# Regrouped gMLP spatial gating: one matmul and one fused vector instruction per group over all eight blocks, in four PSUM banks

A Trainium2 kernel in raw Bass, reviewed for correctness before it was run.

## The reference

~~~python
import math
import jax, jax.numpy as jnp
from jax import lax
import numpy as np
D_MODEL = 1024
BATCH = 1
SEQ = 1024
DEPTH = 1
CHUNK = 64
D_MIX = D_MODEL
W_GROUP = D_MIX // 4
GMLP_GROUPS = 4
GMLP_DG = W_GROUP // GMLP_GROUPS
GMLP_CHUNK = 128
DSA_HEADS = 4
DSA_HEAD_DIM = W_GROUP // DSA_HEADS
IDX_HEADS = 8
IDX_DIM = 32
DSA_TOPK = 256
DSA_QBLK = 128
POOL_GROUPS = 4
POOL_DG = W_GROUP // POOL_GROUPS
POOL_WINDOWS = (2, 4, 8, 16)
SWA_HEADS = 4
SWA_KV_HEADS = 2
SWA_HEAD_DIM = W_GROUP // SWA_HEADS
SWA_WINDOW = 128
REL_BUCKETS = 32
REL_MAX_DIST = 1024
D_FF = 2816
CONV_WIDTH = 3
EPS = 1e-6
NEG_INF = -1e30
IN_WIDTHS = (2 * W_GROUP,
             W_GROUP, W_GROUP, W_GROUP,
             IDX_HEADS * IDX_DIM, IDX_DIM, IDX_HEADS,
             W_GROUP,
             W_GROUP,
             SWA_KV_HEADS * SWA_HEAD_DIM,
             SWA_KV_HEADS * SWA_HEAD_DIM)
N_IN = (2 * W_GROUP + 3 * W_GROUP + IDX_HEADS * IDX_DIM + IDX_DIM + IDX_HEADS
        + W_GROUP + W_GROUP + 2 * SWA_KV_HEADS * SWA_HEAD_DIM)
kernel_name = "hybrid_parallel_mixer_streaming_encoder"
def _rms(x):
    xf = x.astype(jnp.float32)
    return (xf * lax.rsqrt(jnp.mean(xf * xf, axis=-1, keepdims=True) + EPS)).astype(x.dtype)
def rms_norm(x, g):
    return _rms(x) * g
def rel_bucket(rel):
    nb = REL_BUCKETS // 2
    max_exact = nb // 2
    ret = jnp.where(rel > 0, nb, 0)
    n = jnp.abs(rel)
    nf = jnp.maximum(n, 1).astype(jnp.float32)
    large = max_exact + (jnp.log(nf / max_exact) / math.log(REL_MAX_DIST / max_exact)
                         * (nb - max_exact)).astype(jnp.int32)
    large = jnp.minimum(large, nb - 1)
    return ret + jnp.where(n < max_exact, n, large)
def gmlp_mixer(z, ws, bs):
    bsz, seq = z.shape[:2]
    z = jax.nn.gelu(z)
    u, vv = z[..., :W_GROUP], z[..., W_GROUP:]
    vf = vv.reshape(bsz, seq, GMLP_GROUPS, GMLP_DG).astype(jnp.float32)
    mu = vf.mean(-1, keepdims=True)
    var = jnp.mean((vf - mu) ** 2, axis=-1, keepdims=True)
    vn = ((vf - mu) * lax.rsqrt(var + EPS)).astype(z.dtype)
    vn = vn.reshape(bsz, seq // GMLP_CHUNK, GMLP_CHUNK, GMLP_GROUPS, GMLP_DG)
    pos_chunk = jnp.arange(GMLP_CHUNK) // CHUNK
    mask = pos_chunk[:, None] >= pos_chunk[None, :]
    s = jnp.einsum('gij,bnjgd->bnigd', jnp.where(mask, ws, 0), vn) + bs.T[:, :, None]
    return u * s.reshape(bsz, seq, W_GROUP)
def dsa_mixer(q, k, v, qi, ki, wi, rel_tab):
    bsz, seq = q.shape[:2]
    topk = min(DSA_TOPK, seq // 4)
    nblk = seq // DSA_QBLK
    key_chunk = jnp.arange(seq) // CHUNK
    def to_blocks(a):
        return jnp.moveaxis(a.reshape(bsz, nblk, DSA_QBLK, *a.shape[2:]), 1, 0)
    def one_block(args):
        qi_b, wi_b, q_b, blk = args
        qpos = blk * DSA_QBLK + jnp.arange(DSA_QBLK)
        qchunk = qpos // CHUNK
        admissible = key_chunk[None, :] <= qchunk[:, None]
        dots = jnp.einsum('bqhd,bsd->bqhs', qi_b, ki).astype(jnp.float32) * (IDX_DIM ** -0.5)
        score = jnp.einsum('bqh,bqhs->bqs', wi_b.astype(jnp.float32) * (IDX_HEADS ** -0.5),
                           jax.nn.relu(dots))
        score = jnp.where(admissible[None], score, -jnp.inf)
        _, idx = lax.top_k(score, topk)
        valid = (idx // CHUNK) <= qchunk[None, :, None]
        k_sel = jax.vmap(lambda a, i: a[i])(k, idx)
        v_sel = jax.vmap(lambda a, i: a[i])(v, idx)
        bias = rel_tab[rel_bucket(idx - qpos[None, :, None])]
        logits = (jnp.einsum('bqhd,bqkhd->bqhk', q_b, k_sel).astype(jnp.float32)
                  * (DSA_HEAD_DIM ** -0.5) + jnp.moveaxis(bias, -1, 2).astype(jnp.float32))
        logits = jnp.where(valid[:, :, None, :], logits, NEG_INF)
        p = jax.nn.softmax(logits, axis=-1)
        return jnp.einsum('bqhk,bqkhd->bqhd', p.astype(v.dtype), v_sel)
    outs = lax.map(one_block, (to_blocks(qi), to_blocks(wi), to_blocks(q), jnp.arange(nblk)))
    return jnp.moveaxis(outs, 0, 1).reshape(bsz, seq, DSA_HEADS * DSA_HEAD_DIM)
def pool_mixer(z, w, scale):
    bsz, seq = z.shape[:2]
    zf = z.astype(jnp.float32)
    cs = jnp.cumsum(zf, axis=1)
    count = jnp.arange(1, seq + 1, dtype=jnp.float32)[:, None]
    outs = []
    for g, win in enumerate(POOL_WINDOWS):
        sl = slice(g * POOL_DG, (g + 1) * POOL_DG)
        c_g = cs[..., sl]
        lower = jnp.pad(c_g, ((0, 0), (win, 0), (0, 0)))[:, :seq]
        outs.append((c_g - lower) / jnp.minimum(count, win) - zf[..., sl])
    pooled = jnp.concatenate(outs, axis=-1).astype(z.dtype).reshape(bsz, seq, POOL_GROUPS, POOL_DG)
    y = jnp.einsum('bsgc,gcd->bsgd', pooled, w).reshape(bsz, seq, W_GROUP)
    return y * scale
def _shift_chunks(a, s):
    if s == 0:
        return a
    pad = [(0, 0)] * a.ndim
    pad[1] = (s, 0)
    return jnp.pad(a, pad)[:, :a.shape[1]]
def swa_mixer(q, k, v, sinks, rel_tab):
    bsz, seq = q.shape[:2]
    nc = seq // CHUNK
    nband = SWA_WINDOW // CHUNK
    gq = SWA_HEADS // SWA_KV_HEADS
    qc = q.reshape(bsz, nc, CHUNK, SWA_KV_HEADS, gq, SWA_HEAD_DIM)
    kc = k.reshape(bsz, nc, CHUNK, SWA_KV_HEADS, SWA_HEAD_DIM)
    vc = v.reshape(bsz, nc, CHUNK, SWA_KV_HEADS, SWA_HEAD_DIM)
    kb = jnp.concatenate([_shift_chunks(kc, s) for s in range(nband - 1, -1, -1)], axis=2)
    vb = jnp.concatenate([_shift_chunks(vc, s) for s in range(nband - 1, -1, -1)], axis=2)
    i = jnp.arange(CHUNK)[:, None]
    j = jnp.arange(nband * CHUNK)[None, :]
    rel = j - (nband - 1) * CHUNK - i
    bias = jnp.moveaxis(rel_tab[rel_bucket(rel)], -1, 0).reshape(
        SWA_KV_HEADS, gq, CHUNK, nband * CHUNK).astype(jnp.float32)
    logits = (jnp.einsum('bnqkgd,bnjkd->bnkgqj', qc, kb).astype(jnp.float32)
              * (SWA_HEAD_DIM ** -0.5) + bias)
    key_chunk = jnp.arange(nc)[:, None] - (nband - 1) + (jnp.arange(nband * CHUNK) // CHUNK)[None, :]
    logits = jnp.where((key_chunk >= 0)[None, :, None, None, None, :], logits, NEG_INF)
    sink = sinks.astype(jnp.float32).reshape(SWA_KV_HEADS, gq)[:, :, None, None]
    m = jnp.maximum(logits.max(-1, keepdims=True), sink)
    e = jnp.exp(logits - m)
    p = e / (e.sum(-1, keepdims=True) + jnp.exp(sink - m))
    out = jnp.einsum('bnkgqj,bnjkd->bnqkgd', p.astype(v.dtype), vb)
    return out.reshape(bsz, seq, SWA_HEADS * SWA_HEAD_DIM)
def conv_glu(h, w_up, conv_w, conv_b, w_down):
    a, gate = jnp.split(h @ w_up, 2, axis=-1)
    a = lax.conv_general_dilated(a, conv_w[:, None, :], window_strides=(1,),
                                 padding=((CONV_WIDTH - 1, 0),),
                                 dimension_numbers=('NWC', 'WIO', 'NWC'),
                                 feature_group_count=D_FF) + conv_b
    return (jax.nn.gelu(a) * gate) @ w_down
def setup_inputs(seed: int = 0) -> dict:
    key = jax.random.key(seed)
    ks = jax.random.split(key, 20)
    def nrm(k, shape, s):
        return jax.random.normal(k, shape, jnp.float32) * s
    return {
        "x": nrm(ks[0], (BATCH, SEQ, D_MODEL), 1.0),
        "c": nrm(ks[1], (BATCH, D_MODEL), 1.0),
        "w_ada": nrm(ks[2], (DEPTH, D_MODEL, 6 * D_MODEL), 0.5 * D_MODEL ** -0.5),
        "b_ada": nrm(ks[3], (DEPTH, 6 * D_MODEL), 0.01),
        "norm1_g": 1.0 + nrm(ks[4], (DEPTH, D_MODEL), 0.02),
        "norm2_g": 1.0 + nrm(ks[5], (DEPTH, D_MODEL), 0.02),
        "w_in": nrm(ks[6], (DEPTH, D_MODEL, N_IN), D_MODEL ** -0.5),
        "gmlp_ws": nrm(ks[7], (DEPTH, GMLP_GROUPS, GMLP_CHUNK, GMLP_CHUNK), GMLP_CHUNK ** -0.5),
        "gmlp_bs": 1.0 + nrm(ks[8], (DEPTH, GMLP_GROUPS, GMLP_CHUNK), 0.02),
        "pool_w": nrm(ks[9], (DEPTH, POOL_GROUPS, POOL_DG, POOL_DG), POOL_DG ** -0.5),
        "pool_scale": 0.5 + nrm(ks[10], (DEPTH, W_GROUP), 0.1),
        "swa_sinks": nrm(ks[11], (DEPTH, SWA_HEADS), 0.5),
        "rel_bias": nrm(ks[12], (REL_BUCKETS, DSA_HEADS + SWA_HEADS), 0.5),
        "mix_out_g": 1.0 + nrm(ks[13], (DEPTH, D_MIX), 0.02),
        "w_out": nrm(ks[14], (DEPTH, D_MIX, D_MODEL), D_MIX ** -0.5),
        "ffn_w_up": nrm(ks[15], (DEPTH, D_MODEL, 2 * D_FF), D_MODEL ** -0.5),
        "ffn_conv_w": nrm(ks[16], (DEPTH, CONV_WIDTH, D_FF), CONV_WIDTH ** -0.5),
        "ffn_conv_b": nrm(ks[17], (DEPTH, D_FF), 0.01),
        "ffn_w_down": nrm(ks[18], (DEPTH, D_FF, D_MODEL), D_FF ** -0.5),
        "final_g": 1.0 + nrm(ks[19], (D_MODEL,), 0.02),
    }
def reference(x, c, w_ada, b_ada, norm1_g, norm2_g, w_in, gmlp_ws, gmlp_bs, pool_w, pool_scale,
              swa_sinks, rel_bias, mix_out_g, w_out, ffn_w_up, ffn_conv_w, ffn_conv_b, ffn_w_down,
              final_g):
    bsz, seq, _ = x.shape
    offs = np.cumsum(IN_WIDTHS)[:-1].tolist()
    cond = jax.nn.silu(c)
    for l in range(DEPTH):
        mod = cond @ w_ada[l] + b_ada[l]
        sh1, sc1, g1, sh2, sc2, g2 = [m[:, None, :] for m in jnp.split(mod, 6, axis=-1)]
        h = rms_norm(x, norm1_g[l]) * (1.0 + sc1) + sh1
        z = h @ w_in[l]
        za, zq, zk, zv, zqi, zki, zwi, zc, zdq, zdk, zdv = jnp.split(z, offs, axis=-1)
        ya = gmlp_mixer(za, gmlp_ws[l], gmlp_bs[l])
        yb = dsa_mixer(zq.reshape(bsz, seq, DSA_HEADS, DSA_HEAD_DIM),
                       zk.reshape(bsz, seq, DSA_HEADS, DSA_HEAD_DIM),
                       zv.reshape(bsz, seq, DSA_HEADS, DSA_HEAD_DIM),
                       zqi.reshape(bsz, seq, IDX_HEADS, IDX_DIM), zki, zwi,
                       rel_bias[:, :DSA_HEADS])
        yc = pool_mixer(zc, pool_w[l], pool_scale[l])
        yd = swa_mixer(zdq.reshape(bsz, seq, SWA_HEADS, SWA_HEAD_DIM),
                       zdk.reshape(bsz, seq, SWA_KV_HEADS, SWA_HEAD_DIM),
                       zdv.reshape(bsz, seq, SWA_KV_HEADS, SWA_HEAD_DIM),
                       swa_sinks[l], rel_bias[:, DSA_HEADS:])
        y = _rms(jnp.stack([ya, yb, yc, yd], axis=2)).reshape(bsz, seq, D_MIX) * mix_out_g[l]
        x = x + g1 * (y @ w_out[l])
        h = rms_norm(x, norm2_g[l]) * (1.0 + sc2) + sh2
        x = x + g2 * conv_glu(h, ffn_w_up[l], ffn_conv_w[l], ffn_conv_b[l], ffn_w_down[l])
    return rms_norm(x, final_g)
_drawn_inputs = setup_inputs
def setup_inputs(seed=0):
    import zlib
    import numpy as np
    out = dict(_drawn_inputs(seed))
    spreads = {}
    factors = {'b_ada': 3.544,
     'norm1_g': 5.956,
     'norm2_g': 8.0,
     'gmlp_bs': 8.0,
     'swa_sinks': 8.0,
     'mix_out_g': 8.0,
     'ffn_conv_b': 8.0,
     'final_g': 2.83}
    for name, (base, spread) in spreads.items():
        noise = np.random.default_rng([zlib.crc32(name.encode()), seed]).standard_normal(out[name].shape)
        drawn = base * np.exp(spread * noise) if base else spread * noise
        out[name] = __import__('jax').numpy.asarray(drawn.astype(out[name].dtype))
    for name, factor in factors.items():
        out[name] = (out[name] * factor).astype(out[name].dtype)
    return out
~~~

## The kernel before

This version passed the check below.

Parts that the change does not touch are left out, as marked.

~~~python
from contextlib import ExitStack
import numpy as np
import concourse.bass as bass
from concourse import mybir
F32 = mybir.dt.float32
F32R = mybir.dt.float32r
ALU = mybir.AluOpType
ACT = mybir.ActivationFunctionType
AX = mybir.AxisListType.X
P = 128
D = 1024
S = 1024
KD = D // P
NBLK = S // P
HALF = 512
HB = HALF // P
W = 256
DFF = 2816
NF = DFF // P
GROUPS = (8, 8, 6)
EPS = 1e-6
NEG = -1e30
IDX_HEADS, IDX_DIM = 8, 32
HEADS, HD = 4, 64
TOPK = 256
ROUNDS = TOPK // 8
NO_KEY = -3.0e38
TAKEN = -3.4e38
TAKEN_BELOW = -3.2e38
U_QI, U_KIWI, U_Q, U_K, U_V, U_C, U_DQ, U_DK, U_DV, U_A = 0, 2, 3, 5, 7, 9, 11, 13, 14, 15
N_IN = 19
N_OUT = KD
N_FFN = 2 * NF + len(GROUPS) * KD
N_HALF = N_OUT + N_FFN
N_UNITS = N_IN + N_HALF
WI_COL = 32
TOP_BLOCKS = range(2, NBLK)
LATE_BLOCKS = range(HB, NBLK)
BASE = 16512
# ... lines 40 to 48 left out
def build(nc, a, out):
    with ExitStack() as ctx:
        def at(name, shape, offset):
            return nc.alloc_sbuf_tensor_at(name, shape, F32, offset=BASE + offset)
        def sem(name):
            return ctx.enter_context(nc.semaphore(name))
        RA, RB, RC, RD, RE, RG, RH = 0, 65536, 98304, 131072, 155648, 163840, 180736
        RM = RH + 24576
# ... lines 57 to 158 left out
        ps = ctx.enter_context(nc.psum_tensor("ps", [P, 8, 512], F32))
        def r(ap):
            return ap.bitcast(F32R)
        f_dram = nc.dram_tensor("f_dram", (8, S + P), F32, kind="Internal")
        bias_rows = bass.AP(tensor=f_dram, offset=0, ap=[[1, P], [S + P, HEADS], [1, S]])
        qi_dram = nc.dram_tensor("qi_dram", (2, IDX_HEADS, IDX_DIM, S), F32, kind="Internal")
        qk_dram = nc.dram_tensor("qk_dram", (2, 2 * HEADS, HD, S), F32, kind="Internal")
# ... lines 166 to 192 left out
        s_gt, s_ge = sem("s_gt"), sem("s_ge")
        s_lnv, s_lns, s_vn = sem("s_lnv"), sem("s_lns"), sem("s_vn")
        s_gs, s_gy = sem("s_gs"), sem("s_gy")
        s_pad, s_pl, s_pm, s_py = sem("s_pad"), sem("s_pl"), sem("s_pm"), sem("s_py")
        s_wl, s_wm, s_wx, s_wt, s_we, s_wo, s_wy = (sem(f"s_w_{x}") for x in "l m x t e o y".split())
        s_al, s_am, s_ax, s_at, s_ae, s_ao, s_ay = (sem(f"s_a_{x}") for x in "l m x t e o y".split())
        s_wk, s_lm, s_lp = sem("s_wk"), sem("s_lm"), sem("s_lp")
        s_bi, s_mk, s_bm, s_ar = sem("s_bi"), sem("s_mk"), sem("s_bm"), sem("s_ar")
        s_yq, s_yr, s_yn = sem("s_yq"), sem("s_yr"), sem("s_yn")
        s_x2, s_res = sem("s_x2"), sem("s_res")
        s_hin = sem("s_hin")
        s_cin, s_conv, s_gelu, s_act, s_ahi, s_alo, s_c1 = (
            sem(f"s_{x}") for x in "cin conv gelu act ahi alo c1".split())
        s_fo, s_out = sem("s_fo"), sem("s_out")
        s_vc, s_sc_, s_pc = sem("s_vchain"), sem("s_schain"), sem("s_pchain")
        DOTS = dot_chunks()
        chain = {}
        def link(eng, s, ins):
            chain[s.name] = chain.get(s.name, 0) + 1
            ins.then_inc(s, 1)
            eng.wait_ge(s, chain[s.name])
        def half_base(h):
            return N_IN + N_HALF * h
        def group_bases(h):
            n, f, res = half_base(h) + N_OUT, 0, []
            for g, nf in enumerate(GROUPS):
                res.append((g, nf, n, n + 2 * nf, f))
                n += 2 * nf + KD
                f += nf
            return res
        N_SEQ = N_IN + 2 * N_HALF
        def ada_tiles(chunk):
            return [2 * chunk, 2 * chunk + 1, KD + 2 * chunk, KD + 2 * chunk + 1]
        DOT_UNIT = 3
        DOT_STEPS = len(DOTS) // IDX_HEADS
        FIN_BANK = 0
        U_POOL = 13
        POOL_BANKS = ((0, 1), (6, 7))
        Y_BANKS = (0, 1, 6, 7)
        ADA_STEPS = 16
        EARLY = [b for b in TOP_BLOCKS if b not in LATE_BLOCKS]
        early_steps = {s_: 3 if s_ < 3 else 2 for s_ in range(1, ADA_STEPS)}
        assert sum(early_steps.values()) == ROUNDS
        def turned_through(I):
            return sum(-(-(J // HEADS + 1) // 4) for J in range(I + 1))
        def raw_ready(n):
            return s_raw[n % 2], 16 * (n // 2 + 1)
        block = ctx.enter_context(nc.Block())
        @block.sync
        def _(sp):
            sp.dma_start(cond[:], a["c"].partition_broadcast(P)).then_inc(s_cload, 16)
            sp.dma_start(rel[:], a["rel_bias"]).then_inc(s_rel, 16)
            sp.dma_start(onehot[:], a["onehot"]).then_inc(s_rel, 16)
            for name, dst in (("b_ada", b_ada), ("norm_g", norm_g), ("mix_g", mix_g), ("fin_g", fin_g),
                              ("conv_w", conv_w), ("gm_b", gm_b), ("ident", ident), ("ws_t", ws_t),
                              ("pool_w", pool_w), ("pool_c", pool_c)):
                sp.dma_start(dst[:], a[name]).then_inc(s_par, 16)
            sp.dma_start(sinks[:], a["sinks"].partition_broadcast(P)).then_inc(s_par, 16)
            sp.dma_start(pool_s[:], a["pool_s"].partition_broadcast(P)).then_inc(s_par, 16)
            xs = a["x"].rearrange("(k p) s -> p k s", p=P)
            for i in range(2):
                sp.dma_start(x_sb[:, :, HALF * i:HALF * i + HALF], xs[:, :, HALF * i:HALF * i + HALF]
                             ).then_inc(s_x[i], 16)
            w = a["w"].rearrange("u p k c -> u p (k c)")
            def load(n):
                if n >= 2:
                    sp.wait_ge(s_wlo, n - 1)
                sp.dma_start(w_raw[:, n % 2], w[n]).then_inc(s_raw[n % 2], 16)
            wa = a["w_ada"].rearrange("(c p) d -> p c d", p=P)
            for i in range(4):
                if i >= 2:
                    sp.wait_ge(s_ada, 2 * (i - 1))
# ... lines 265 to 289 left out
        def _(pool):
# ... lines 291 to 298 left out
            def doubled(src, win, dst, row):
                plink(pool.tensor_tensor(dst[row:P, 2 * win - 1:], src[row:P, 2 * win - 1:],
                                         src[row:P, win - 1:16 + S - win], ALU.add))
            def pool_out(tile, row, sums, win):
                rows = slice(row, row + 64)
                plink(pool.tensor_tensor(sums[rows, 16:32], sums[rows, 16:32], pool_c[rows, tile], ALU.mult))
                plink(pool.tensor_scalar(sums[rows, 32:], sums[rows, 32:], 1.0 / win, None, ALU.mult))
# ... lines 306 to 310 left out
            pool.wait_ge(s_eps, 3)
            pool.memset(ws_t[64:128, :, 0:64], 0.0).then_inc(s_eps, 1)
            pool.wait_ge(s_eps, 4)
            def ada_products(chunk):
# ... lines 315 to 357 left out
            def sink_column(b):
                pool.tensor_copy(logit[:, b % 2, :, 2 * P:2 * P + 1], sinks[:].unsqueeze(2)).then_inc(s_wk, 1)
            pool.wait_ge(s_gemm, N_IN)
            sink_column(0)
            sink_column(1)
            for b in range(NBLK):
# ... lines 364 to 366 left out
                plink(pool.tensor_tensor(vn[:, b].rearrange("p (g c) -> p g c", c=64),
                                         gm[:, b, W:].rearrange("p (g c) -> p g c", c=64),
                                         st3[:, 4 * b:4 * b + 4].unsqueeze(2).to_broadcast([P, 4, 64]), ALU.subtract))
                pool.tensor_tensor(gm_sq[:, b % 2], vn[:, b], vn[:, b], ALU.mult).then_inc(s_lp, 1)
                if b + 2 < NBLK:
                    pool.wait_ge(s_wt, 2 * b + 2)
                    sink_column(b + 2)
            for h in range(2):
# ... lines 375 to 381 left out
                for b in range(max(2, HB * h), HB * (h + 1)):
                    for hd in range(HEADS):
                        I = HEADS * b + hd
# ... lines 385 to 387 left out
                        pool.tensor_tensor(bias_m[:, I % 2, 0:P * (b + 1)],
                                           backwards((bias_1 if h else bias_0)[:, hd, 0:P * (b + 1)]), sc,
                                           ALU.add).then_inc(s_bm, 1)
                pairs(nb, N_OUT // 2)
                for g, nf, nu, nd, f0 in group_bases(h):
                    F = 2 + NF * h + f0
# ... lines 394 to 402 left out
        def _(act):
# ... lines 404 to 550 left out
            for b in range(NBLK):
                act.wait_ge(s_gt, b + 1)
                act.activation(gm[:, b], ps[:, 4 + b % 2], ACT.Copy).then_inc(s_ge, 1)
            hi(N_IN + 1)
            act.dma_start(bias_0[:], bias_rows).then_inc(s_tb, 16)
# ... lines 556 to 568 left out
                        act.activation(p_t[:, b % 2, 4 * j + 1:4 * j + 4:2], src[:, 1::2], ACT.Copy).then_inc(s_we, 1)
                    else:
                        act.activation(p_t[:, b % 2, 4 * j:4 * j + 4], src, ACT.Copy).then_inc(s_we, 1)
            act.wait_ge(s_lnv, NBLK)
            act.activation(st2[:, 0:32], st[:, 0:32], ACT.Sqrt, bias=eps[:], scale=1.0 / 64).then_inc(s_lns, 1)
            n_pt = [0]
            for h in range(2):
                nb = half_base(h)
                def exps(i):
                    b = HB * h + i // 2
                    for e in range(2):
                        hd = 2 * (i % 2) + e
                        I = HEADS * b + hd
                        lg = logit4[:, I % 4, 0:P * (b + 1)]
                        act.wait_ge(s_am, I + 1)
                        act.activation(lg, lg, ACT.Exp, bias=sm_neg[:, b % 2, hd:hd + 1],
                                       accum_out=sm_sum[:, b % 2, hd:hd + 1]).then_inc(s_ax, 1)
                def probs_back(i):
                    b = HB * h + i // 2
                    for e in range(2):
                        I = HEADS * b + 2 * (i % 2) + e
                        for t in range(0, b + 1, 4):
                            m = min(4, b + 1 - t)
                            act.wait_ge(s_at, n_pt[0] + 1)
                            if t == 0 and I >= 2:
                                act.wait_ge(s_ao, I - 1)
                            act.activation(p_t[:, I % 2, t:t + m],
                                           ps[:, 6 if n_pt[0] % 2 == 0 else 1].rearrange("p (h c) -> p h c", h=4)[:, 0:m],
                                           ACT.Copy).then_inc(s_ae, 1)
                            n_pt[0] += 1
                def y_squares(b):
                    act.wait_ge(s_ay, b + 1)
                    if b == 0:
                        act.wait_ge(s_gy, NBLK)
                        act.wait_ge(s_py, 1)
                        act.wait_ge(s_wy, NBLK)
                    else:
                        act.wait_ge(s_yq, 4 * b)
                    for m in range(4):
                        at_ = 4 * (b % HB) + m
                        act.activation(junk[:, m], y[:, b, W * m:W * m + W], ACT.Square,
                                       accum_out=st[:, at_:at_ + 1]).then_inc(s_yq, 1)
                def results(hh):
                    for g in range(KD):
                        act.wait_ge(s_fo, KD * hh + g + 1)
                        act.dma_start(out.rearrange("(k p) s -> p k s", p=P)[:, g, HALF * hh:HALF * hh + HALF],
                                      fin_o[:, g]).then_inc(s_out, 16)
                if h == 1:
                    act.wait_ge(s_gemm, nb)
                    for b in range(HB, HB + 2):
                        load_queries(b)
                    root(3, FIN_BANK)
                exps(0)
                for i in range(2 * HB):
                    probs_back(i)
                    if i in (0, 2):
                        b = HB * h + i // 2
                        act.wait_ge(s_al, HEADS * (b + 1))
                        load_queries(b + 2)
                    if h == 1 and i == 1:
                        results(0)
                    if i % 2 == 0 and i > 0:
                        y_squares(HB * h + i // 2 - 1)
                    if i + 1 < 2 * HB:
                        exps(i + 1)
                y_squares(HB * h + HB - 1)
                act.wait_ge(s_yq, 16 * (h + 1))
# ... lines 636 to 655 left out
                J = 4 * KD * h
# ... lines 657 to 662 left out
                for g, nf, nu, nd, f0 in group_bases(h):
                    F = 2 + NF * h + f0
# ... lines 665 to 685 left out
        def _(dve):
            def vlink(ins):
                link(dve, s_vc, ins)
            dve.wait_ge(s_par, 16 * 12)
            def add_squares(n0, count, ring, acc):
                for n in range(n0, n0 + count):
                    dve.wait_ge(s_sq, n + 1)
                    dve.tensor_tensor(acc, acc, ring[:, n % 2], ALU.add).then_inc(s_sa, 1)
                    dve.wait_ge(s_sa, n + 1)
            def root(m, diag):
# ... lines 696 to 710 left out
            def split_tiles(t0, n0, count, make, tmp, lo_t, shift):
# ... lines 712 to 714 left out
                for g in range(count):
# ... lines 716 to 721 left out
                    dve.scalar_tensor_tensor(out=r(lo_), in0=tmp[:, g % 2], scalar=shift(g), in1=hi_,
                                             op0=ALU.add, op1=ALU.subtract).then_inc(s_nl, 1)
            def xcols(t, n):
                return t[:, n // 2, HALF * (n % 2):HALF * (n % 2) + HALF]
# ... lines 726 to 754 left out
            def accumulate(quad):
                for i in range(4 * quad, 4 * quad + 4):
# ... lines 757 to 762 left out
                    else:
                        dve.wait_ge(s_acc, i)
                        dve.scalar_tensor_tensor(out=dst, in0=relu_r[:, i % 4, 0:n], scalar=wgt, in1=dst,
                                                 op0=ALU.mult, op1=ALU.add).then_inc(s_acc, 1)
                if h == IDX_HEADS - 1 and k0 + n == P * (b + 1):
                    dve.wait_ge(s_acc, 4 * quad + 4)
# ... lines 769 to 785 left out
            def mask_of(b):
                vlink(dve.tensor_scalar(sc_of(b), sc_of(b), TAKEN_BELOW, NEG, ALU.is_gt, ALU.mult))
            taken = 0
            for step in range(ADA_STEPS):
# ... lines 790 to 803 left out
            dve.wait_ge(s_ada, 40)
            vlink(dve.tensor_tensor(mod[:, 16:48], ada[:, 16:48], b_ada[:, 16:48], ALU.add))
            vlink(dve.tensor_scalar(scale_g[:, 1], mod[:, 4 * KD:5 * KD], 1.0, None, ALU.add))
            dve.tensor_tensor(scale_g[:, 1], scale_g[:, 1], norm_g[:, 1], ALU.mult).then_inc(s_mod, 1)
            def by_group(ap):
                return ap.rearrange("p (g c) -> p g c", c=64)
            def ln_mean(b):
                mean = st3[:, 4 * b:4 * b + 4]
                dve.wait_ge(s_ge, b + 1)
                vlink(dve.tensor_reduce(mean, by_group(gm[:, b, W:]), AX, ALU.add))
                dve.tensor_scalar(mean, mean, 1.0 / 64, None, ALU.mult).then_inc(s_lm, 1)
            def ln_var(b):
                dve.wait_ge(s_lp, b + 1)
                dve.tensor_reduce(st[:, 4 * b:4 * b + 4], by_group(gm_sq[:, b % 2]), AX, ALU.add).then_inc(s_lnv, 1)
            dve.wait_ge(s_swb, 16)
            vlink(dve.memset(swa_bias[:, :, 192:256], NEG))
            vlink(dve.memset(swa_bias[64:128, :, 128:192], NEG))
            vlink(dve.memset(swa_bias[0:64, :, 0:64], NEG))
            def swa_softmax(b):
                c0 = P if b == 0 else 0
# ... lines 824 to 826 left out
                if b >= 2:
                    dve.wait_ge(s_wt, 2 * b - 2)
                vlink(dve.scalar_tensor_tensor(out=lg[:, :, c0:2 * P], in0=src[:, :, c0:], scalar=HD ** -0.5,
                                               in1=backwards(swa_bias[:, :, 0:2 * P - c0]), op0=ALU.mult, op1=ALU.add))
                dve.wait_ge(s_wk, b + 1)
                vlink(dve.tensor_reduce(sm_max[:, b % 3], lg[:, :, c0:], AX, ALU.max))
                dve.tensor_scalar(sm_neg[:, b % 3], sm_max[:, b % 3], -1.0, None, ALU.mult).then_inc(s_wm, 1)
            def swa_out(b):
                dve.wait_ge(s_wx, HEADS * (b + 1))
                vlink(dve.reciprocal(sm_rec[:, b % 3], sm_sum[:, b % 3]))
                dve.wait_ge(s_wo, b + 1)
                dve.tensor_tensor(y[:, b, 3 * W:].rearrange("p (h c) -> p h c", h=HEADS),
                                  ps[:, 7 if b % 2 == 0 else 0, 0:W].rearrange("p (h c) -> p h c", h=HEADS),
                                  sm_rec[:, b % 3].unsqueeze(2).to_broadcast([P, HEADS, HD]),
                                  ALU.mult).then_inc(s_wy, 1)
            swa_softmax(0)
            dve.wait_ge(s_pm, 1)
            for par in range(2):
                cols = slice(64 * par, 64 * par + 64)
                for q4 in range(2):
                    ins = dve.tensor_tensor(
                        y[:, HB * q4:HB * q4 + HB, 2 * W:3 * W].rearrange("p b (a c) -> p b a c", a=2)[:, :, :, cols],
                        ps[:, POOL_BANKS[par][q4]].rearrange("p (b a c) -> p b a c", b=HB, a=2),
                        pool_s[:].rearrange("p (a c) -> p a c", a=2)[:, :, cols].unsqueeze(1)
                        .to_broadcast([P, HB, 2, 64]), ALU.mult)
            ins.then_inc(s_py, 1)
            for b in range(NBLK):
                if b + 1 < NBLK:
                    swa_softmax(b + 1)
                ln_mean(b)
                if b >= 1:
                    ln_var(b - 1)
                    swa_out(b - 1)
            ln_var(NBLK - 1)
            swa_out(NBLK - 1)
            def gmlp_outputs():
                dve.wait_ge(s_lns, 1)
                vlink(dve.reciprocal(st3[:, 0:32], st2[:, 0:32]))
                for b in range(NBLK):
                    dve.tensor_tensor(by_group(vn[:, b]), by_group(vn[:, b]),
                                      st3[:, 4 * b:4 * b + 4].unsqueeze(2).to_broadcast([P, 4, 64]),
                                      ALU.mult).then_inc(s_vn, 1)
                for b in range(NBLK):
                    dve.wait_ge(s_gs, b + 1)
                    vlink(dve.tensor_tensor(by_group(vn[:, b]),
                                            by_group(ps[:, 6 if b % 2 == 0 else 1, 0:W]),
                                            gm_b[:].unsqueeze(2).to_broadcast([P, 4, 64]), ALU.add))
                    dve.tensor_tensor(y[:, b, 0:W], vn[:, b], gm[:, b, 0:W], ALU.mult).then_inc(s_gy, 1)
            R0 = 2 * ROUNDS
            m = len(LATE_BLOCKS)
            rounds = [0]
            for h in range(2):
                nb = half_base(h)
                dve.wait_ge(s_tb, 16 * (h + 1))
                bias_t = bias_1 if h else bias_0
                dve.memset(bias_t[0:64, :, 0:64], NEG).then_inc(s_bi, 1)
                dve.wait_ge(s_bi, h + 1)
                def soft(i):
                    b = HB * h + i // 2
                    n = P * (b + 1)
                    for e in range(2):
                        hd = 2 * (i % 2) + e
                        I = HEADS * b + hd
                        dve.wait_ge(s_al, I + 1)
                        if I >= 4:
                            dve.wait_ge(s_at, turned_through(I - 4))
                        if b >= 2:
                            dve.wait_ge(s_bm, I - 7)
                            bias = bias_m[:, I % 2, 0:n]
                        else:
                            bias = backwards(bias_t[:, hd, 0:n])
                        dve.scalar_tensor_tensor(out=logit4[:, I % 4, 0:n],
                                                 in0=ps[:, 2 + 2 * e:4 + 2 * e].rearrange("p a c -> p (a c)")[:, 0:n],
                                                 scalar=HD ** -0.5, in1=bias,
                                                 op0=ALU.mult, op1=ALU.add).then_inc(s_ar, 1)
                    for e in range(2):
                        hd = 2 * (i % 2) + e
                        I = HEADS * b + hd
                        dve.wait_ge(s_ar, I + 1)
                        vlink(dve.tensor_reduce(sm_max[:, b % 2, hd:hd + 1], logit4[:, I % 4, 0:n], AX, ALU.max))
                        dve.tensor_scalar(sm_neg[:, b % 2, hd:hd + 1], sm_max[:, b % 2, hd:hd + 1], -1.0, None,
                                          ALU.mult).then_inc(s_am, 1)
# ... lines 909 to 920 left out
                for i in range(2 * HB):
                    if i + 2 < 2 * HB:
                        soft(i + 2)
                    if i % 2 == 1:
                        b = HB * h + i // 2
                        dve.wait_ge(s_ax, HEADS * (b + 1))
                        vlink(dve.reciprocal(sm_rec[:, b % 2], sm_sum[:, b % 2]))
                        dve.wait_ge(s_ao, HEADS * (b + 1))
                        dve.tensor_tensor(y[:, b, W:2 * W].rearrange("p (h c) -> p h c", h=HEADS),
                                          ps[:, 7 if b % 2 == 0 else 0, 0:W].rearrange("p (h c) -> p h c", h=HEADS),
                                          sm_rec[:, b % 2].unsqueeze(2).to_broadcast([P, HEADS, HD]),
                                          ALU.mult).then_inc(s_ay, 1)
                dve.wait_ge(s_yr, h + 1)
                vlink(dve.reciprocal(st3[:, 0:16], st2[:, 0:16]))
                for m_ in range(4):
                    dve.tensor_tensor(diag_y[:, m_], ident[:].unsqueeze(1).to_broadcast([P, HB, P]),
                                      st3[:, 0:16].rearrange("p (t m) -> p m t", m=4)[:, m_].unsqueeze(2)
                                      .to_broadcast([P, HB, P]), ALU.mult).then_inc(s_yn, 1)
                n0 = 16 + 16 * h
                for g in range(KD):
                    dve.wait_ge(s_nh, n0 + g + 1)
                    dve.scalar_tensor_tensor(out=r(y_lo[:, g]), in0=ps[:, Y_BANKS[g % 4]], scalar=mix_g[:, g:g + 1],
                                             in1=y_hi[:, g], op0=ALU.mult, op1=ALU.subtract).then_inc(s_nl, 1)
                def column_loop(base, gate, q0, beside=lambda i: None, i0=0, i1=KD // 2, sums=True):
                    if q0 and sums:
                        vlink(dve.memset(sum2[:], 0.0))
                    with dve.Fori(i0, i1, 1) as i:
                        for j in range(2):
                            dve.wait_ge(s_gemm, base + j + 1 + 2 * i)
                            o = x2[:, j + 2 * i]
                            dve.scalar_tensor_tensor(out=o, in0=ps[:, 2 + j], scalar=mod[:, bass.ds(gate + j + 2 * i, 1)],
                                                     in1=o, op0=ALU.mult, op1=ALU.add).then_inc(s_res, 1)
                            if q0:
                                dve.wait_ge(s_sq, q0 + j + 1 + 2 * i)
                                dve.wait_ge(s_sa, q0 + j + 2 * i)
                                dve.tensor_tensor(sum2[:], sum2[:], sq2[:, j], ALU.add).then_inc(s_sa, 1)
                        beside(i)
                dve.wait_ge(s_x2, 16 * (h + 1))
# ... lines 959 to 971 left out
                for g, nf, nu, nd, f0 in group_bases(h):
                    F = 2 + NF * h + f0
                    with dve.Fori(0, nf // 2, 1) as i:
                        for u in range(2):
# ... lines 976 to 978 left out
                            dve.scalar_tensor_tensor(out=conv_t[:, u], in0=conv_in[:, u, 1:HALF + 1],
                                                     scalar=conv_w[:, f0 + u + 2 * i, 1:2], in1=conv_t[:, u],
                                                     op0=ALU.mult, op1=ALU.add).then_inc(s_c1, 1)
                            dve.wait_ge(s_c1, f + 1)
                            dve.scalar_tensor_tensor(out=conv_t[:, u], in0=conv_in[:, u, 0:HALF],
                                                     scalar=conv_w[:, f0 + u + 2 * i, 0:1], in1=conv_t[:, u],
                                                     op0=ALU.mult, op1=ALU.add).then_inc(s_conv, 1)
                            base = R0 + m * rounds[0] + m * u + 2 * m * i
                            if h == 0:
# ... lines 988 to 1017 left out
        def _(pe):
# ... lines 1019 to 1025 left out
            def over_features(m, bank, sums, diag):
                pe.wait_ge(s_sa, KD * (m + 1))
                for t in range(HB):
                    mm = pe.matmul(ps[:, bank, t:t + 1], sums[:, P * t:P * t + P], ones[:, 0:1], start=True, stop=True)
                mm.then_inc(s_ms, 1)
                pe.wait_ge(s_dg, m + 1)
                pe.matmul(ps[:, bank], ones[:], diag[:], start=True, stop=True).then_inc(s_bc, 1)
            pe.wait_ge(s_eps, 4)
            pe.wait_ge(s_fs, 1)
            over_features(0, 4, sum_x, diag_x)
            over_features(1, 5, sum_x, diag_x)
            def gemm(slot, nk, parts, ready, *waits, tiles=None, beside=None):
# ... lines 1038 to 1040 left out
                for kk in range(nk):
# ... lines 1042 to 1049 left out
                    if beside and not last_k:
                        beside(kk)
                mm.then_inc(s_gemm, 1)
            def in_parts(n):
                return [(2 * (n % 2) + i,
                         lambda kk, i=i: h_hi[:, kk, HALF * i:HALF * i + HALF],
                         lambda kk, i=i: h_lo[:, kk, HALF * i:HALF * i + HALF]) for i in range(2)]
            def dots(quad):
# ... lines 1058 to 1064 left out
                for i in range(4 * quad, 4 * quad + 4):
                    b, k0, n, h = DOTS[i]
                    pe.matmul(ps[:, 4 + i % 4, 0:n], r(qi_st[:, b % 2, h]), r(ki_st[:, k0:k0 + n]),
                              start=True, stop=True).then_inc(s_dot, 1)
            def v_turn(g, src):
                if g > 0:
# ... lines 1071 to 1075 left out
            for n in range(N_IN):
                if n == DOT_UNIT:
                    pe.wait_ge(s_ev, U_KIWI + 1)
                    pe.wait_ge(s_nl, 16)
                    for b in TOP_BLOCKS:
                        mm = pe.matmul(ps[:, 6, 8 * (b - 2):8 * (b - 2) + 8], kiwi[:, P * b:P * b + P],
                                       ident[:, WI_COL:WI_COL + IDX_HEADS], start=True, stop=True)
                    mm.then_inc(s_wi, 1)
                step = n - DOT_UNIT
                gemm(n % 2, KD, in_parts(n), n + 1, *([(s_ev, n - 1)] if n >= 2 else []),
# ... lines 1086 to 1109 left out
            def swa_logits(b):
# ... lines 1111 to 1114 left out
                for h in (0, 2, 1, 3):
                    rows = slice(64 * (h // 2), 64 * (h // 2) + 64)
                    mm = pe.matmul(ps[:, bank + h // 2, 2 * P * (h % 2) + c0:2 * P * (h % 2) + 2 * P],
                                   dq[rows, h % 2, P * b:P * b + P], dk[rows, P * (b - 1) + c0:P * (b + 1)],
                                   start=True, stop=True)
                mm.then_inc(s_wl, 1)
            swa_logits(0)
            pe.wait_ge(s_pl, 1)
            for b in range(NBLK):
                for g in (0, 1, 2, 3):
                    rows = slice(64 * (g % 2), 64 * (g % 2) + 64)
                    at_ = P * (b % HB) + 64 * (g // 2)
                    mm = pe.matmul(ps[:, POOL_BANKS[g % 2][b // HB], at_:at_ + 64],
                                   zc[g // 2][rows, 16 + P * b:16 + P * b + P], pool_w[rows, g // 2],
                                   start=True, stop=True)
            mm.then_inc(s_pm, 1)
            def swa_values(b):
                cs = [1] if b == 0 else [0, 1]
                pe.wait_ge(s_we, 2 * b + 2)
                if b >= 2:
                    pe.wait_ge(s_wy, b - 1)
                for h in range(HEADS):
                    for c in cs:
                        mm = pe.matmul(ps[:, 7 if b % 2 == 0 else 0, HD * h:HD * h + HD],
                                       p_t[:, b % 2, 2 * h + c], dv[:, b - 1 + c, HD * (h // 2):HD * (h // 2) + HD],
                                       start=(c == cs[0]), stop=(c == 1))
                mm.then_inc(s_wo, 1)
            for b in range(NBLK):
                if b + 1 < NBLK:
                    swa_logits(b + 1)
                if b == 0:
                    pe.wait_ge(s_py, 1)
                pe.wait_ge(s_wx, HEADS * b + 2)
                lg = logit[:, b % 2]
                for j in range(2):
                    if b >= 1:
                        pe.wait_ge(s_we, 2 * b - 1 + j)
                    if j == 1:
                        pe.wait_ge(s_wx, HEADS * b + 4)
                    for hh in range(2):
                        for c in ([1] if b == 0 else [0, 1]):
                            at_ = P * (2 * hh + c)
                            tr = pe.transpose(ps[:, 6 if j == 0 else 1, at_:at_ + P],
                                              lg[:, 2 * j + hh, P * c:P * c + P], ident[:])
                    tr.then_inc(s_wt, 1)
                if b >= 1:
                    swa_values(b - 1)
            swa_values(NBLK - 1)
            def gmlp_gating():
                pe.wait_ge(s_eps, 4)
                pe.wait_ge(s_we, 2 * NBLK)
                for b in range(NBLK):
                    pe.wait_ge(s_vn, b + 1)
                    if b >= 2:
                        pe.wait_ge(s_gy, b - 1)
                    for g in range(4):
                        mm = pe.matmul(ps[:, 6 if b % 2 == 0 else 1, 64 * g:64 * g + 64], ws_t[:, g],
                                       vn[:, b, 64 * g:64 * g + 64], start=True, stop=True)
                    mm.then_inc(s_gs, 1)
                pe.wait_ge(s_gy, NBLK)
            n_pt = [0]
            for h in range(2):
                def logits(i):
                    b, t = HB * h + i // 2, i % 2
                    I = HEADS * b + 2 * t
                    n = P * (b + 1)
                    if I > 0:
                        pe.wait_ge(s_ar, I)
                    pe.wait_ge(s_kst, 32)
                    pe.wait_ge(s_qst[b % 2], 64 * (b // 2 + 1))
                    for e in range(2):
                        for c in range(0, n, 512):
                            w_ = min(512, n - c)
                            for part in range(2):
                                mm = pe.matmul(ps[:, 2 + 2 * e + c // 512, 0:w_], r(q_st[:, b % 2, part, 2 * t + e]),
                                               r(k_st[:, 2 * t + e, c:c + w_]), start=(part == 0), stop=(part == 1))
                        mm.then_inc(s_al, 1)
                if h == 0:
                    pe.wait_ge(s_wm, NBLK)
                else:
                    pe.wait_ge(s_res, 2 + 4 * KD)
                logits(0)
                if h == 0:
                    gmlp_gating()
                else:
                    over_features(3, FIN_BANK, sum2, diag2)
                logits(1)
                for i in range(2 * HB):
                    b = HB * h + i // 2
                    turned = []
                    for e in range(2):
                        I = HEADS * b + 2 * (i % 2) + e
                        pe.wait_ge(s_ax, I + 1)
# ... lines 1208 to 1218 left out
                    for e in range(2):
                        hd = 2 * (i % 2) + e
                        I = HEADS * b + hd
# ... lines 1222 to 1226 left out
                        for t in range(b + 1):
                            mm = pe.matmul(ps[:, 7 if b % 2 == 0 else 0, HD * hd:HD * hd + HD], p_t[:, I % 2, t],
                                           v[:, t, HD * hd:HD * hd + HD], start=(t == 0), stop=(t == b))
                        mm.then_inc(s_ao, 1)
                pe.wait_ge(s_ay, HB * (h + 1))
                n0 = 16 + 16 * h
                for g in range(KD):
# ... lines 1234 to 1236 left out
                    for t in range(4):
                        tr = pe.matmul(ps[:, Y_BANKS[g % 4], P * t:P * t + P], y[:, HB * h + t, P * g:P * g + P],
                                       diag_y[:, g // 2, t], start=True, stop=True)
                    tr.then_inc(s_nt, 1)
                def column_loop(base, J, nk, xh, xl, tiles=None):
# ... lines 1242 to 1246 left out
                J = 4 * KD * h
# ... lines 1248 to 1250 left out
                for g, nf, nu, nd, f0 in group_bases(h):
                    F = 2 + NF * h + f0
# ... lines 1253 to 1275 left out
def weight_units(w_in, w_out, w_up, w_down):
    def cols(*runs):
        part = np.concatenate([w_in[:, x0:x1] for x0, x1 in runs], axis=1)
        if part.shape[1] < P:
# ... lines 1280 to 1302 left out
def kernel(x, c, w_ada, b_ada, norm1_g, norm2_g, w_in, gmlp_ws, gmlp_bs, pool_w, pool_scale,
# ... lines 1304 to 1332 left out
    ins = {n: nc.dram_tensor(f"in_{n}", v.shape, F32, kind="ExternalInput").ap() for n, v in arrays.items()}
    out = nc.dram_tensor("out", (D, S), F32, kind="ExternalOutput").ap()
# ... lines 1335 to 1338 left out
~~~

## The change

The gating stage of the gMLP mixer ran block by block, with four 64-column matmuls and two vector instructions for each of the eight blocks, alternating between two PSUM banks. The new version normalises all of `vn` in one vector instruction. It then issues one 512-column matmul per group, each into its own bank from `GATE_BANKS`, and forms `(s + bias) * u` with one `scalar_tensor_tensor` per group. This cuts the instruction count, removes the ping-pong between TensorE and VectorE, and drops the temporary write back into `vn`.

~~~diff
--- before.py
+++ after.py
@@ -227,8 +227,9 @@
         DOT_STEPS = len(DOTS) // IDX_HEADS
         FIN_BANK = 0
         U_POOL = 13
         POOL_BANKS = ((0, 1), (6, 7))
+        GATE_BANKS = (6, 1, 7, 0)
         Y_BANKS = (0, 1, 6, 7)
         ADA_STEPS = 16
         EARLY = [b for b in TOP_BLOCKS if b not in LATE_BLOCKS]
         early_steps = {s_: 3 if s_ < 3 else 2 for s_ in range(1, ADA_STEPS)}
@@ -598,9 +599,9 @@
                             n_pt[0] += 1
                 def y_squares(b):
                     act.wait_ge(s_ay, b + 1)
                     if b == 0:
-                        act.wait_ge(s_gy, NBLK)
+                        act.wait_ge(s_gy, 4)
                         act.wait_ge(s_py, 1)
                         act.wait_ge(s_wy, NBLK)
                     else:
                         act.wait_ge(s_yq, 4 * b)
@@ -861,18 +862,18 @@
             swa_out(NBLK - 1)
             def gmlp_outputs():
                 dve.wait_ge(s_lns, 1)
                 vlink(dve.reciprocal(st3[:, 0:32], st2[:, 0:32]))
-                for b in range(NBLK):
-                    dve.tensor_tensor(by_group(vn[:, b]), by_group(vn[:, b]),
-                                      st3[:, 4 * b:4 * b + 4].unsqueeze(2).to_broadcast([P, 4, 64]),
-                                      ALU.mult).then_inc(s_vn, 1)
-                for b in range(NBLK):
-                    dve.wait_ge(s_gs, b + 1)
-                    vlink(dve.tensor_tensor(by_group(vn[:, b]),
-                                            by_group(ps[:, 6 if b % 2 == 0 else 1, 0:W]),
-                                            gm_b[:].unsqueeze(2).to_broadcast([P, 4, 64]), ALU.add))
-                    dve.tensor_tensor(y[:, b, 0:W], vn[:, b], gm[:, b, 0:W], ALU.mult).then_inc(s_gy, 1)
+                vg = vn[:].rearrange("p b (g c) -> p (b g) c", c=64)
+                dve.tensor_tensor(vg, vg, st3[:, 0:32].unsqueeze(2).to_broadcast([P, 4 * NBLK, 64]),
+                                  ALU.mult).then_inc(s_vn, 1)
+                for g in range(4):
+                    cols = slice(64 * g, 64 * g + 64)
+                    dve.wait_ge(s_gs, g + 1)
+                    dve.scalar_tensor_tensor(out=y[:, :, cols],
+                                             in0=ps[:, GATE_BANKS[g]].rearrange("p (b c) -> p b c", b=NBLK),
+                                             scalar=gm_b[:, g:g + 1], in1=gm[:, :, cols],
+                                             op0=ALU.add, op1=ALU.mult).then_inc(s_gy, 1)
             R0 = 2 * ROUNDS
             m = len(LATE_BLOCKS)
             rounds = [0]
             for h in range(2):
@@ -1162,17 +1163,14 @@
             swa_values(NBLK - 1)
             def gmlp_gating():
                 pe.wait_ge(s_eps, 4)
                 pe.wait_ge(s_we, 2 * NBLK)
-                for b in range(NBLK):
-                    pe.wait_ge(s_vn, b + 1)
-                    if b >= 2:
-                        pe.wait_ge(s_gy, b - 1)
-                    for g in range(4):
-                        mm = pe.matmul(ps[:, 6 if b % 2 == 0 else 1, 64 * g:64 * g + 64], ws_t[:, g],
-                                       vn[:, b, 64 * g:64 * g + 64], start=True, stop=True)
-                    mm.then_inc(s_gs, 1)
-                pe.wait_ge(s_gy, NBLK)
+                pe.wait_ge(s_wy, NBLK)
+                pe.wait_ge(s_vn, 1)
+                for g in range(4):
+                    pe.matmul(ps[:, GATE_BANKS[g]], ws_t[:, g], vn[:, :, 64 * g:64 * g + 64],
+                              start=True, stop=True).then_inc(s_gs, 1)
+                pe.wait_ge(s_gy, 4)
             n_pt = [0]
             for h in range(2):
                 def logits(i):
                     b, t = HB * h + i // 2, i % 2
~~~

## The check

The check is the build for the chip, then a run in the instruction-level simulator with its race detector on. The run must end, and the outputs must be finite and agree with the reference within bounds. The ways it can end:

A. it passes
B. a data race: two accesses to the same memory (SBUF, PSUM or DRAM) that nothing orders, a PSUM bank conflict among them
C. a semaphore race: a wait that different increments can meet, or an increment or clear that is not ordered with a wait and can change what the wait sees
D. deadlock or hang: instructions wait on each other for ever, whether the build finds the cycle, the simulator stops, or the run times out
E. NaN or inf turns up in an output or on the way
F. wrong values: finite, but they differ from the reference by more than the check allows
G. a read of memory that was never written or still holds another tile's data, or an access out of bounds
H. the build refuses the kernel: no space, an operand or instruction that the hardware rules do not allow, or a check of the builder such as low-precision accumulation
I. the chip stops the program with an error

## The review, before the run

**PSUM banks 6, 1, 7, 0.** This is the largest change, because banks 7 and 0 are new to this stage.
- Banks 6 and 1 last held the sliding-window transposes, which ScalarE reads. `pe.wait_ge(s_we, 2 * NBLK)` covers all 16 copies.
- Banks 7 and 0 last held `swa_values`, which VectorE reads in `swa_out`. TensorE had only waited up to `s_wy >= 6`. The added `pe.wait_ge(s_wy, NBLK)` covers the last two reads, including bank 0 for block 7.
- The pooling results in the same banks were released earlier by `s_py`.
- `logits(0)` runs just before and touches only banks 2 and 4 for block 0.
- After the stage, `pe.wait_ge(s_gy, 4)` comes before `logits(1)`, before any probability transpose into 6 or 1, and before any value matmul into 7 or 0.
- While VectorE reads group g's bank, TensorE writes a different one, so there is no bank conflict.

**Semaphore counts.**
- `s_vn` now gets one increment and TensorE waits for 1.
- `s_gs` gets four from TensorE, and VectorE waits for `g + 1`, at most 4.
- `s_gy` gets four from VectorE. TensorE and `y_squares(0)` both wait for 4.
- Each of the three has a single incrementing engine in the code shown.
- A forgotten `NBLK` wait on any of them in a left-out line would hang. None is visible, and both visible `s_gy` totals were updated.

**Deadlock.** VectorE reaches `gmlp_outputs` after `swa_out(NBLK - 1)`, so `s_wy` reaches 8 first. `s_lns` needs `s_lnv` at 8, which `ln_var` has already produced. TensorE's `logits(0)` needs no `s_ar`, since I = 0. The shape matches the old code: normalise, matmul, consume, final wait.

**`vn`.** GpSimd writes each block and then increments `s_lp` after its square, which also reads `vn`. VectorE has waited for `s_lp` of 8 in `ln_var`. The reciprocal into `st3` is linked before the multiply reads it. VectorE no longer rewrites `vn` while TensorE is reading, so the old write-after-read hazard is gone.

**Layouts.** `vn` is [P, 8, 256].
- `"p b (g c) -> p (b g) c"` merges strides 256 and 64 × 4, giving 32 runs of 64. Index 4b+g matches `st3[:, 4 * b:4 * b + 4]`.
- The moving operand `vn[:, :, 64 * g:64 * g + 64]` streams 8 × 64 = 512 columns in (b, c) order. `ps[:, GATE_BANKS[g]].rearrange("p (b c) -> p b c", b=NBLK)` undoes exactly that.
- 512 fp32 columns fill one 2 KiB bank, which the Trainium skill's PSUM page gives as the limit of a single matmul. Each matmul starts and stops its own group.

**Arithmetic.** The bias depends on the output position (the partition) and the group, so `gm_b[:, g:g + 1]` is the right per-partition scalar. Add then multiply by `gm[:, :, cols]` uses the first 256 columns of `gm`, which hold u. The output columns 64g..64g+63 of `y` match the reference order.

**Operands.** There is one PSUM input and one SBUF input, all starting at partition 0, so the two-PSUM-input and quadrant rules do not apply.

**`y`.** The new writes are strided over all blocks but touch only columns 0 to 255. VectorE is the only writer of `y` in the code shown. ScalarE reads after `s_gy` 4, `s_py` and `s_wy`. TensorE has itself waited for `s_gy` 4.

**SBUF reuse.** Whatever later overlays `gm` or `vn` was ordered by the end of this stage. `s_gy` at 4 still follows all reads by VectorE and, through `s_gs`, all reads by TensorE.

**Least trusted place.** The matmul takes a flat [P, 512] output against a [P, 8, 64] moving operand, and a builder that compares shapes instead of element counts would refuse it. `over_features` passes a whole diagonal tile to a flat bank, which is probably the same pattern, but its allocation is not shown. Next is a stale count in a left-out line.

Chances: A 83%, B 4%, C 1%, D 4%, E 0.5%, F 2%, G 1%, H 4%, I 0.5%.

Forecast: A

## The result

The version passed the check.

## Which parts matter

Each of these was run through the same check:

- the change without its part at lines 602 to 602 (from `act.wait_ge(s_gy, NBLK)`) of the kernel before: deadlocked ("DeadlockException: Deadlock detected! / simulate(): machine quiescent with 9 timeline(s) still parked — deadlock: /   core 0 I-1702: parked on SemWait { wait: SyncWait { sync_type: semaphore, id: 164, ant_name: Some("s_gy"), wait_mode: sem_ge_imm, wait_value: Some(8), wait_reg: None }, receive_overhead_ns: 4 }")
- the change without its part at lines 865 to 874 (from `for b in range(NBLK):`) of the kernel before: failed with a data race ("RaceCondition: Single-core race (core 0) / READ(vn_53) without proper synchronization with prior op WRITE(vn_53) which is DVE instruction #484, but this READ is only synchronized with DVE instructions through #483. / Prior Instruction I-4141 : DVE TensorTensor out=[dt.float32@vn_53_set+256:[[2048, 128], [1, 256]]] in=[dt.float32@vn_53_set+256:[[2048, 128], [1, 256]], dt.float32@st3_138_set+4:[[32, 128], [1, 4], [0, 64]]] op=AluOpType.mult  update:S[s_vn]++1")
- the change without its part at lines 1166 to 1174 (from `for b in range(NBLK):`) of the kernel before: deadlocked ("DeadlockException: Deadlock detected! / simulate(): machine quiescent with 38 timeline(s) still parked — deadlock: /   core 0 I-1666: parked on SemWait { wait: SyncWait { sync_type: semaphore, id: 179, ant_name: Some("s_a_t"), wait_mode: sem_ge_imm, wait_value: Some(1), wait_reg: None }, receive_overhead_ns: 8 }")

## Why

The change alters what one increment means. Before, `s_vn`, `s_gs` and `s_gy` counted blocks, up to 8. Afterwards `s_vn` counts one instruction over all blocks, and `s_gs` and `s_gy` count four column groups. The version holds because producers and waiters moved together, as the three partial runs show.

**`vn` from VectorE to TensorE.** Each new matmul reads `vn[:, :, 64 * g:64 * g + 64]`, which spans all eight blocks. One multiply writes all of `vg` and raises `s_vn` once, so `pe.wait_ge(s_vn, 1)` is enough.

With the old VectorE loop kept, the first increment covers block 0 only. That run raced: the unordered write is at `vn_53_set+256`, 256 elements wide, with `st3` at offset 4. By the code's `vn[:, b]` and `st3[:, 4 * b:4 * b + 4]`, this is block 1.

**`s_vn` the other way.** With the old TensorE loop kept, its second trip waits for `s_vn` to reach 2. VectorE has one increment to give and then waits in order for `s_gs` 1 to 4. The first trip supplies `s_gs` 1. After that VectorE waits for 2, while TensorE is still before the matmuls that would raise it. The run deadlocked. The tool names a wait on `s_a_t` for 1. The attention transposes follow `gmlp_gating()` in TensorE's order, so that wait is a consequence further along.

**`s_gy` to ScalarE.** `y_squares(0)` follows `s_ay` and then waits on `s_gy`. VectorE's `gmlp_outputs` raises it four times and nothing shown raises it again. Left at `NBLK`, the wait asks for 8, and the run deadlocked on exactly that wait. The value 4 is also not too small. Each increment covers one 64-column strip of every block, so all four strips are needed before block 0 can be squared. A wait of 3 might still not race (not run): VectorE raises `s_ay` after waiting for `s_ao`, and TensorE raises `s_ao` after its own `pe.wait_ge(s_gy, 4)`, so by the code shown the `s_ay` wait already stands behind all four strips. Later blocks need no wait of their own, because ScalarE has already seen 4.

**Banks.** `GATE_BANKS` gives four different banks, so TensorE can write the next group while VectorE reads the last. Banks 6 and 1 are released by `pe.wait_ge(s_we, 2 * NBLK)`, and banks 7 and 0 by `pe.wait_ge(s_wy, NBLK)`. `pe.wait_ge(s_gy, 4)` ends the stage before those banks are used again.

The `s_wy` wait was never removed alone. VectorE issues `swa_out(NBLK - 1)` before the multiply that raises `s_vn`, so the later `s_vn` wait probably covers those reads too (not run).

**Layout and numbers.** The moving operand streams 8 × 64 = 512 columns in (block, column) order, and `"p (b c) -> p b c"` restores it. `st3` index 4b+g matches `"p b (g c) -> p (b g) c"`. The bias is one value per output position and group, so `gm_b[:, g:g + 1]` is the right scalar. The passing comparison confirms the whole path; no run isolates one of these mappings.

The runs do not settle which single waits are redundant, or whether the stage is faster.

## On a chip

Two engines on one PSUM bank and quadrant at once raise an error on the chip, by the skill's PSUM page; the distinct `GATE_BANKS` and the `s_we`, `s_wy`, `s_gs` and `s_gy` waits keep them apart in the code. The matmul and VectorE increments are attached to the producing instructions, which that page requires for a completion signal. Nothing shown measures a chip run or its time.

## The review in hindsight

The forecast was right. The deciding step was the recount under "Semaphore counts", together with "both visible `s_gy` totals were updated": two of the three partial runs are exactly the hangs that a mismatch there produces. The third, a race on `vn`, is the danger in lowering the `s_vn` wait to 1. The review covered that only from the other side, by noting one increment and one wait. It did not say that the old multiply loop would make the same wait too weak.

One step was looser than it reads. The added `s_wy` wait was credited with covering the last two reads of banks 7 and 0. That is true, but VectorE's order already places those reads before the `s_vn` increment that TensorE waits for, so the safety may not depend on the added line (not run).

The place marked as least trusted, a flat [P, 512] output against a [P, 8, 64] moving operand, was accepted by the build.

## What to carry to other kernels

When work is regrouped from blocks to groups, or from many instructions to one, write down what one increment of each semaphore now covers, then recount every wait on every engine. A wait above the total that is ever raised hangs, as with `s_gy` at 8 and the second `s_vn` trip. A wait left too low against a finer producer races where no other wait orders the access, as with `s_vn` at 1 over eight separate multiplies. Look for the waiter far from the edited stage too: here one sat on ScalarE in `y_squares`.
